# A change to a kernel

A Trainium2 kernel in Tile. Each change is traced through the code before it is run; then its result is given, and at the end why.

## The inputs

From the reference program:

~~~python
D_MODEL = 1024
BATCH = 1
SEQ = 1024
DEPTH = 1
MEM_LEN = 256
RET_HEADS = 8
RET_DK = 64
RET_DV = 64
RET_CHUNK = 128
RET_WIDTH = RET_HEADS * RET_DV
RET_THETA_BASE = 10000.0
DIFF_HEADS = 4
DIFF_DQK = 64
DIFF_DV = 2 * DIFF_DQK
DIFF_WIDTH = DIFF_HEADS * DIFF_DV
Q_BLOCK = 128
MIX_WIDTH = RET_WIDTH + DIFF_WIDTH
RET_QK_COLS = RET_HEADS * RET_DK
DIFF_QK_COLS = DIFF_HEADS * 2 * DIFF_DQK
IN_SIZES = (RET_QK_COLS, RET_QK_COLS, RET_WIDTH, RET_WIDTH, DIFF_QK_COLS, DIFF_QK_COLS, DIFF_WIDTH)
IN_COLS = 2 * RET_QK_COLS + 2 * RET_WIDTH + 2 * DIFF_QK_COLS + DIFF_WIDTH
XATTN_HEADS = 4
XATTN_DH = D_MODEL // XATTN_HEADS
FFN_HIDDEN = -(-(8 * D_MODEL) // (3 * 256)) * 256
EPS = 1e-6
kernel_name = "hymba_retention_diffattn_memxattn_swiglu"
_drawn_inputs = setup_inputs
def setup_inputs(seed: int = 0) -> dict:
    key = jax.random.key(seed)
    ks = jax.random.split(key, 24)
    f32 = jnp.float32
    def w(k, shape, fan_in):
        return jax.random.normal(k, shape, f32) * (fan_in ** -0.5)
    def gain(k, shape):
        return 1.0 + 0.02 * jax.random.normal(k, shape, f32)
    L = DEPTH
    return {
        "x": jax.random.normal(ks[0], (BATCH, SEQ, D_MODEL), f32),
        "mem": jax.random.normal(ks[1], (BATCH, MEM_LEN, D_MODEL), f32),
        "norm_mix": gain(ks[2], (L, D_MODEL)),
        "w_in": w(ks[3], (L, D_MODEL, IN_COLS), D_MODEL),
        "diff_q_gain": gain(ks[4], (L, DIFF_DQK)),
        "diff_k_gain": gain(ks[5], (L, DIFF_DQK)),
        "diff_lambda": 0.1 * jax.random.normal(ks[6], (L, 4, DIFF_DQK), f32),
        "diff_subln": gain(ks[7], (L, DIFF_DV)),
        "group_scale": gain(ks[8], (L, MIX_WIDTH)),
        "w_out": w(ks[9], (L, MIX_WIDTH, D_MODEL), MIX_WIDTH),
        "norm_x": gain(ks[10], (L, D_MODEL)),
        "norm_mem": gain(ks[11], (L, D_MODEL)),
        "xq": w(ks[12], (L, D_MODEL, D_MODEL), D_MODEL),
        "xkv": w(ks[13], (L, D_MODEL, 2 * D_MODEL), D_MODEL),
        "xq_gain": gain(ks[14], (L, XATTN_DH)),
        "xk_gain": gain(ks[15], (L, XATTN_DH)),
        "xo": w(ks[16], (L, D_MODEL, D_MODEL), D_MODEL),
        "norm_ffn": gain(ks[17], (L, D_MODEL)),
        "w_gate": w(ks[18], (L, D_MODEL, FFN_HIDDEN), D_MODEL),
        "w_up": w(ks[19], (L, D_MODEL, FFN_HIDDEN), D_MODEL),
        "w_down": w(ks[20], (L, FFN_HIDDEN, D_MODEL), FFN_HIDDEN),
    }
def setup_inputs(seed=0):
    import zlib
    import numpy as np
    out = dict(_drawn_inputs(seed))
    spreads = {}
    factors = {'diff_q_gain': 6.183,
     'diff_k_gain': 5.316,
     'diff_subln': 5.216,
     'group_scale': 4.805,
     'norm_x': 8.0,
     'norm_mem': 8.0,
     'xq_gain': 8.0,
     'xk_gain': 8.0,
     'norm_ffn': 13.698}
    for name, (base, spread) in spreads.items():
        noise = np.random.default_rng([zlib.crc32(name.encode()), seed]).standard_normal(out[name].shape)
        drawn = base * np.exp(spread * noise) if base else spread * noise
        out[name] = __import__('jax').numpy.asarray(drawn.astype(out[name].dtype))
    for name, factor in factors.items():
        out[name] = (out[name] * factor).astype(out[name].dtype)
    return out
~~~

## The kernel

This version passes the check below.

~~~python
from contextlib import ExitStack
import numpy as np
import concourse.bacc as bacc
import concourse.bass as bass
import concourse.tile as tile
from concourse import bass_utils, mybir
F32 = mybir.dt.float32
F32R = mybir.dt.float32r
I32 = mybir.dt.int32
AF = mybir.ActivationFunctionType
ALU = mybir.AluOpType
AX = mybir.AxisListType
P = 128
S = 1024
D = 1024
NT = 8
KB = 8
M = 256
HID = 2816
NH = HID // P
EPS = 1e-6
MAGIC = 0x5F3759DF
FFN_CHUNKS = [4, 4, 4, 4, 4, 2]
G_MIX, G_MEM, G_GS, G_SUB, G_DQ, G_DK, G_XQ, G_XK = 0, 8, 16, 24, 25, 26, 27, 29
NG = 31
U_RET, U_DIF, U_OUT, U_KV, U_XQ, U_XO, U_GU, U_DN = 0, 16, 28, 36, 52, 60, 68, 112
NU = 134
NW, NST, NT4, NH1, NH5, LEAD = 11, 3, 6, 12, 8, 4
TC = {}
def body(ctx, tc, a, out):
    nc = tc.nc
    ve, sc, gp, sp = nc.vector, nc.scalar, nc.gpsimd, nc.sync
    class pe:
        @staticmethod
        def matmul(*args, **kw):
            return tc.keep_in_program_order(nc.tensor.matmul(*args, **kw))
        @staticmethod
        def transpose(*args, **kw):
            return tc.keep_in_program_order(nc.tensor.transpose(*args, **kw))
    cp = ctx.enter_context(tc.tile_pool(name="const", bufs=1))
    big = ctx.enter_context(tc.tile_pool(name="big", bufs=2))
    stp = ctx.enter_context(tc.tile_pool(name="stp", bufs=NST))
    up = ctx.enter_context(tc.tile_pool(name="up", bufs=NW))
    kvp = ctx.enter_context(tc.tile_pool(name="kvp", bufs=2))
    tp4 = ctx.enter_context(tc.tile_pool(name="tp4", bufs=NT4))
    sm = ctx.enter_context(tc.tile_pool(name="sm", bufs=2))
    drp = ctx.enter_context(tc.tile_pool(name="drp", bufs=1, space=bass.MemoryType.DRAM))
    ps_mm = ctx.enter_context(tc.tile_pool(name="ps_mm", bufs=2, space=bass.MemoryType.PSUM))
    ps_s = ctx.enter_context(tc.tile_pool(name="ps_s", bufs=2, space=bass.MemoryType.PSUM))
    ps_ms = ctx.enter_context(tc.tile_pool(name="ps_ms", bufs=2, space=bass.MemoryType.PSUM))
    def t4(name, dt=F32):
        return tp4.tile([P, 1024], dt, tag="t4", name=name)
    def kv8(name, dt=F32):
        return kvp.tile([P, 2, 1024], dt, tag="kv", name=name)
    def mm(name):
        return ps_mm.tile([P, 512], F32, tag="mm", name=name)
    def ms(name):
        return ps_ms.tile([P, 512], F32, tag="ms", name=name)
    def s2(name):
        return ps_s.tile([P, 1024], F32, tag="S", name=name)
    def small(n, tag, name):
        return sm.tile([P, n], F32, tag=tag, name=name)
    def bc(ap, n):
        return ap.unsqueeze(2).broadcast_to([ap.shape[0], ap.shape[1], n])
    def low(eng, dst, src, hi):
        eng.tensor_tensor(out=dst, in0=src, in1=hi.bitcast(F32), op=ALU.subtract)
    def raw(name):
        return stp.tile([P, 1024], F32, tag="st", name=name)
    def unit(i, name, eng=None, pool=None, heng=None, stage=raw):
        st = stage(f"st_{name}")
        sp.dma_start(st, a["w"][i])
        hi, lo = ((pool or up).tile([P, 1024], F32R, tag="w", name=f"u{x}_{name}") for x in "hl")
        if heng is None:
            sc.copy(hi, st)
        else:
            heng.tensor_copy(hi, st)
        low(eng or gp, lo, st, hi)
        return hi, lo
    def mm3(ps, pairs, start=True, stop=True):
        n = len(pairs)
        for i, ((lh, ll), (rh, rl)) in enumerate(pairs):
            pe.matmul(ps, lh, rh, start=start and i == 0, stop=False)
            pe.matmul(ps, lh, rl, start=False, stop=False)
            pe.matmul(ps, ll, rh, start=False, stop=stop and i == n - 1)
    def mmf(ps, pairs):
        n = len(pairs)
        for i, (l, r) in enumerate(pairs):
            pe.matmul(ps, l, r, start=i == 0, stop=i == n - 1)
    def rsqrt(ss, n, mean, name):
        xh = small(32, "rs_x", f"rx_{name}")[:, :n]
        y = small(32, "rs_y", f"ry_{name}")[:, :n]
        w = small(32, "rs_w", f"rw_{name}")[:, :n]
        ve.tensor_scalar(out=ss, in0=ss, scalar1=mean, scalar2=EPS, op0=ALU.mult, op1=ALU.add)
        ve.tensor_scalar(out=xh, in0=ss, scalar1=-0.5, scalar2=None, op0=ALU.mult)
        ve.tensor_scalar(out=y.bitcast(I32), in0=ss.bitcast(I32), scalar1=1, scalar2=None,
                         op0=ALU.logical_shift_right)
        ve.tensor_scalar(out=y.bitcast(I32), in0=y.bitcast(I32), scalar1=-1, scalar2=MAGIC,
                         op0=ALU.mult, op1=ALU.add)
        for it in range(3):
            ve.tensor_tensor(out=w, in0=y, in1=y, op=ALU.mult)
            ve.tensor_tensor(out=w, in0=w, in1=xh, op=ALU.mult)
            dst = ss if it == 2 else y
            ve.scalar_tensor_tensor(out=dst, in0=w, scalar=1.5, in1=y, op0=ALU.add, op1=ALU.mult)
    def halves(name):
        return [big.tile([P, KB, 2, 512], F32R, tag="A", name=f"{name}{h}") for h in range(2)]
    def tok(hv, k, t):
        ap = hv[t // 4]
        o = (t % 4) * P
        return ap[:, k, 0, o:o + P], ap[:, k, 1, o:o + P]
    p1 = ExitStack()
    c1 = p1.enter_context(tc.tile_pool(name="c1", bufs=1))
    h1p = p1.enter_context(tc.tile_pool(name="h1p", bufs=NH1))
    h5p = p1.enter_context(tc.tile_pool(name="h5p", bufs=NH5))
    uqp = p1.enter_context(tc.tile_pool(name="uqp", bufs=2))
    t4p = p1.enter_context(tc.tile_pool(name="t4p", bufs=3))
    def h1(name, dt=F32):
        return h1p.tile([P, 256], dt, tag="h1", name=name)
    def t4b(name):
        return t4p.tile([P, 1024], F32, tag="t4b", name=name)
    def h5(name):
        return h5p.tile([P, P], F32, tag="h5", name=name)
    def const(pool, name, shape, eng=gp):
        t = pool.tile(list(shape), F32, tag=name, name=name)
        eng.dma_start(t, a[name])
        return t
    gains = const(cp, "gains", (P, NG), eng=sc)
    xT = halves("xT")
    order = [("d", 0), ("r", 0), ("d", 1), ("r", 1), ("d", 2), ("r", 2), ("d", 3), ("r", 3)]
    def load_group(kind, g):
        if kind == "r":
            return [unit(U_RET + 4 * g + i, f"r{g}_{i}") for i in range(4)]
        return [unit(U_DIF + 3 * g + i, f"d{g}_{i}", pool=uqp if i == 0 else up) for i in range(3)]
    def load_xT(q, j):
        st = raw(f"xs{q}_{j}")
        s3 = st.rearrange("p (k t) -> p k t", k=4)
        sp.dma_start(s3, a["xT"][:, 4 * j:4 * j + 4, 256 * q:256 * q + 256])
        hv, o = xT[q // 2], 256 * (q % 2)
        for i in range(4):
            k = 4 * j + i
            g = gains[:, G_MIX + k:G_MIX + k + 1]
            sc.activation(hv[:, k, 0, o:o + 256], s3[:, i], AF.Copy, scale=g)
            ve.scalar_tensor_tensor(out=hv[:, k, 1, o:o + 256], in0=s3[:, i], scalar=g,
                                    in1=hv[:, k, 0, o:o + 256].bitcast(F32), op0=ALU.mult, op1=ALU.subtract)
    rstd = cp.tile([P, NT], F32, tag="rstd", name="rstd")
    rstd2 = cp.tile([P, NT], F32, tag="rstd2", name="rstd2")
    def token_norm(q):
        for t in (2 * q, 2 * q + 1):
            xt = t4(f"x_{t}")
            sp.dma_start(xt, a["x"][t])
            sc.activation(xt, xt, AF.Square, accum_out=rstd[:, t:t + 1])
        sl = rstd[:, 2 * q:2 * q + 2]
        with tc.high_priority():
            rsqrt(sl, 2, 1.0 / D, f"x{q}")
        ve.tensor_tensor(out=rstd2[:, 2 * q:2 * q + 2], in0=sl, in1=sl, op=ALU.mult)
        for t in (2 * q, 2 * q + 1):
            gp.tensor_scalar(out=tab[:, t], in0=tab[:, t], scalar1=rstd[:, t:t + 1], scalar2=None, op0=ALU.mult)
    w0 = [unit(U_DIF, "d0_0", eng=ve, pool=uqp)]
    load_xT(0, 0)
    load_xT(0, 1)
    w0 += [unit(U_DIF + i, f"d0_{i}", eng=(ve, gp)[i - 1], heng=ve, stage=t4) for i in (1, 2)]
    ones = const(cp, "ones", (P, 3))
    ident = const(cp, "ident", (P, P))
    tab = const(c1, "tab", (P, NT, 2, 32))
    causal = const(c1, "causal", (P, P))
    zeta = const(c1, "zeta", (P, 8))
    token_norm(0)
    for q in range(1, 4):
        load_xT(q, 0)
        load_xT(q, 1)
        token_norm(q)
    lam_t = t4("lam_t")
    lamv = lam_t[:, 0:256].rearrange("p (a d) -> p a d", a=4)
    gp.dma_start(lamv, a["lamv"])
    lp = lam_t[:, 256:384].rearrange("p (a d) -> p a d", a=2)
    lsum = small(2, "lsum", "lsum")
    neglam = cp.tile([P, 1], F32, tag="neglam", name="neglam")
    ve.tensor_tensor(out=lp, in0=lamv[:, 0::2, :], in1=lamv[:, 1::2, :], op=ALU.mult)
    ve.tensor_reduce(out=lsum, in_=lp, axis=AX.X, op=ALU.add)
    sc.activation(lsum, lsum, AF.Exp)
    ve.tensor_tensor(out=neglam, in0=lsum[:, 1:2], in1=lsum[:, 0:1], op=ALU.subtract)
    ve.tensor_scalar(out=neglam, in0=neglam, scalar1=-0.2, scalar2=None, op0=ALU.add)
    gx = cp.tile([P, 11], F32, tag="gx", name="gx")
    ve.tensor_scalar(out=gx[:, 0:4], in0=gains[:, G_GS:G_GS + 4], scalar1=0.5, scalar2=None, op0=ALU.mult)
    ve.tensor_scalar(out=gx[:, 4:8], in0=gains[:, G_GS + 4:G_GS + 8], scalar1=gains[:, G_SUB:G_SUB + 1],
                     scalar2=0.8, op0=ALU.mult, op1=ALU.mult)
    ve.tensor_scalar(out=gx[:, 8:9], in0=gains[:, G_DK:G_DK + 1], scalar1=0.125, scalar2=None, op0=ALU.mult)
    ve.tensor_scalar(out=gx[:, 9:11], in0=gains[:, G_XK:G_XK + 2], scalar1=1.0 / 16, scalar2=None, op0=ALU.mult)
    ve.tensor_tensor(out=gx[:, 9:11], in0=gx[:, 9:11], in1=gains[:, G_XQ:G_XQ + 2], op=ALU.mult)
    Rs = []
    for i in range(2):
        r = c1.tile([P, P], F32, tag=f"R{i}", name=f"R{i}")
        gp.memset(r, 0.0)
        Rs.append(r)
    mix_d = drp.tile([KB, P, S], F32, tag="mix", name="mix_d")
    mixT = [None, None]
    def to_mix(om, kb, gain):
        mx = []
        def half(h, last):
            pt = ms(f"mt_{kb}_{h}")
            for t in range(4):
                pe.transpose(pt[:, t * P:t * P + P], om[:, (4 * h + t) * P:(4 * h + t + 1) * P], ident)
            if last:
                sc.activation(mixT[h][:, kb, 0, :], pt, AF.Copy, scale=gain)
                ve.scalar_tensor_tensor(out=mixT[h][:, kb, 1, :], in0=pt, scalar=gain,
                                        in1=mixT[h][:, kb, 0, :].bitcast(F32), op0=ALU.mult, op1=ALU.subtract)
                return
            if h == 0:
                mx.append(t4(f"mx{kb}"))
            sc.activation(mx[0][:, 512 * h:512 * h + 512], pt, AF.Copy, scale=gain)
            if h == 1:
                sp.dma_start(mix_d[kb], mx[0])
        return [lambda last: half(0, last), lambda last: half(1, last)]
    log_g = np.log1p(-(2.0 ** (-5.0 - np.arange(8))))
    pend2, pend3 = [], []
    def cols(u, k, n, o=0, w=None):
        kk = 1024 // n
        b = n * (k % kk) + o
        w = n if w is None else w
        hi, lo = u[k // kk]
        return hi[:, b:b + w], lo[:, b:b + w]
    class Ret:
        def __init__(self, g, w):
            self.g, self.w = g, w
            self.msk = c1.tile([P, 2, P], F32, tag="msk", bufs=2, name=f"msk{g}")
            gp.dma_start(self.msk, a["msk"][:, g])
            self.xi = c1.tile([P, P], F32, tag="xi", bufs=2, name=f"xi{g}")
            gp.dma_start(self.xi, a["xi"][:, g])
            self.o, self.rg = t4b(f"ro{g}"), t4b(f"rg{g}")
            self.st = {}
        def gemm(self, t, i):
            if i == 0:
                self.ps = mm(f"g_r{self.g}_{t}")
            g, ps = self.g, self.ps
            mm3(ps, [(tok(xT, k, t), cols(self.w, k, 512)) for k in (2 * i, 2 * i + 1)], start=i == 0, stop=i == 3)
            if i < 3:
                return
            A, B, qk, v = (h1(f"r{x}{g}_{t}") for x in "ABqv")
            v = v[:, 0:P]
            self.st[t] = qk, v
            r32 = lambda ap: ap.rearrange("p (a b) -> p a b", b=32)
            src = r32(ps[:, 0:256])
            cosb = tab[:, t, 0:1, :].broadcast_to([P, 8, 32])
            sinb = tab[:, t, 1:2, :].broadcast_to([P, 8, 32])
            A, B, dst = r32(A), r32(B), r32(qk)
            ve.tensor_tensor(out=A, in0=src, in1=cosb, op=ALU.mult)
            ve.tensor_tensor(out=B, in0=src, in1=sinb, op=ALU.mult)
            gp.tensor_tensor(out=dst[:, 0::2, :], in0=A[:, 0::2, :], in1=B[:, 1::2, :], op=ALU.subtract)
            gp.tensor_tensor(out=dst[:, 1::2, :], in0=A[:, 1::2, :], in1=B[:, 0::2, :], op=ALU.add)
            sc.activation(v, ps[:, 256:384], AF.Copy, scale=rstd[:, t:t + 1])
            sc.activation(self.rg[:, t * P:t * P + P], ps[:, 384:512], AF.Copy, scale=rstd[:, t:t + 1])
        def e1(self, n):
            pass
        e3 = e1
        def m1(self, n):
            qk, v = self.st[n]
            nm = f"{self.g}_{n}"
            tp = ms(f"rt{nm}")
            pe.transpose(tp[:, 0:128], qk[:, 0:128], ident)
            pe.transpose(tp[:, 128:256], qk[:, 128:256], ident)
            self.qT, self.kT = h5(f"rqT{nm}"), h5(f"rkT{nm}")
            ve.tensor_tensor(out=self.qT, in0=tp[:, 0:128], in1=self.xi, op=ALU.mult)
            sc.copy(self.kT, tp[:, 128:256])
            if n < NT - 1:
                self.kz = h5(f"rkz{nm}")
                gp.tensor_tensor(out=self.kz.rearrange("p (h d) -> p h d", h=2),
                                 in0=qk[:, 128:256].rearrange("p (h d) -> p h d", h=2),
                                 in1=bc(zeta[:, 2 * self.g:2 * self.g + 2], 64), op=ALU.mult)
            pend2.append(lambda: self.m2(n))
            pend3.append(lambda: self.m3(n))
        def m2(self, n):
            nm = f"{self.g}_{n}"
            qk, v = self.st[n]
            self.sk = sk = s2(f"rsk{nm}")
            for h in range(2):
                q = slice(64 * h, 64 * h + 64)
                pe.matmul(sk[:, 512 * h:512 * h + P], self.kT[q, :], self.qT[q, :], start=True, stop=True)
            if n < NT - 1:
                pe.matmul(sk[:, 128:256], self.kz, v, start=True, stop=True)
            self.scm = h1(f"rsc{nm}").rearrange("p (h c) -> p h c", h=2)
            ve.tensor_tensor(out=self.scm, in0=sk.rearrange("p (h c) -> p h c", h=2)[:, :, 0:P], in1=self.msk,
                             op=ALU.mult)
        def m3(self, n):
            g = self.g
            qk, v = self.st.pop(n)
            sk = self.sk
            ops = ms(f"rop{g}_{n}")
            if n > 0:
                pe.matmul(ops[:, 0:128], self.qT, Rs[(n - 1) % 2], start=True, stop=False)
            for h in range(2):
                pe.matmul(ops[:, 64 * h:64 * h + 64], self.scm[:, h, :], v[:, 64 * h:64 * h + 64],
                          start=n == 0, stop=n == 0 or h == 1)
            if n < NT - 1:
                for h in range(2):
                    q = slice(64 * h, 64 * h + 64)
                    dst = Rs[n % 2][q, q]
                    kv = sk[q, 128 + 64 * h:192 + 64 * h]
                    if n == 0:
                        ve.tensor_copy(dst, kv)
                    else:
                        ve.scalar_tensor_tensor(out=dst, in0=Rs[(n - 1) % 2][q, q],
                                                scalar=float(np.exp(log_g[2 * g + h] * P)),
                                                in1=kv, op0=ALU.mult, op1=ALU.add)
            sc.copy(self.o[:, n * P:n * P + P], ops[:, 0:128])
            if n == NT - 1:
                self.finish()
        def finish(self):
            g, o, rg = self.g, self.o, self.rg
            ss = small(16, "ss16", f"rss{g}")
            p64 = lambda ap: ap.rearrange("p (a d) -> p a d", d=64)
            sqs = []
            def f0(last):
                sqs.append(t4(f"rsq{g}"))
                sc.activation(sqs[0], o, AF.Square)
                ve.tensor_reduce(out=ss, in_=p64(sqs[0]), axis=AX.X, op=ALU.add)
            def f1(last):
                sc.activation(sqs[0], rg, AF.Tanh, scale=0.5)
                rsqrt(ss, 16, 1.0 / 64, f"r{g}")
            def f2(last):
                ve.scalar_tensor_tensor(out=rg, in0=sqs[0], scalar=1.0, in1=rg, op0=ALU.add, op1=ALU.mult)
                gp.tensor_tensor(out=rg, in0=rg, in1=o, op=ALU.mult)
            def f3(last):
                ve.tensor_tensor(out=p64(o), in0=p64(rg), in1=bc(ss, 64), op=ALU.mult)
            fins.extend([f0, f1, f2, f3] + to_mix(o, g, gx[:, g:g + 1]))
    class Diff:
        def __init__(self, g, w):
            self.g, self.w = g, w
            self.kT = kv8(f"dkT{g}", F32R)
            self.kv = kvp.tile([P, NT, 2 * P], F32, tag="kv", name=f"dkv{g}")
            self.o = t4b(f"do{g}")
            self.q, self.ks, self.ss = {}, {}, {}
        def qgemm(self, p, i):
            w, g = self.w, self.g
            nm = f"{g}_{p}"
            if i == 0:
                self.psq = mm(f"q{nm}")
            ps = self.psq
            hv, o = xT[p // 2], 256 * (p % 2)
            mm3(ps[:, 0:256], [(cols(w[:1], k, 128), (hv[:, k, 0, o:o + 256], hv[:, k, 1, o:o + 256]))
                               for k in range(4 * i, 4 * i + 4)], start=i == 0, stop=i == 1)
            if i == 0:
                return
            gq = gains[:, G_DQ:G_DQ + 1]
            qh, ql, sq = h1(f"dqh{nm}", F32R), h1(f"dql{nm}", F32R), h1(f"dqs{nm}")
            sc.activation(qh, ps[:, 0:256], AF.Copy, scale=gq)
            sc.activation(sq, ps[:, 0:256], AF.Square)
            ve.scalar_tensor_tensor(out=ql, in0=ps[:, 0:256], scalar=gq, in1=qh.bitcast(F32),
                                    op0=ALU.mult, op1=ALU.subtract)
            self.q[p] = qh, ql, sq
        def kvgemm(self, t, k0, k1):
            if k0 == 0:
                self.ps = mm(f"kv{self.g}_{t}")
            mm3(self.ps[:, 0:256], [(tok(xT, k, t), cols(self.w[1:], k, 256)) for k in range(k0, k1)],
                start=k0 == 0, stop=k1 == KB)
        def gemm(self, t, i):
            if t % 2 == 0:
                if i < 2:
                    self.qgemm(t // 2, i)
                    return
                k0, k1 = 4 * (i - 2), 4 * (i - 1)
            else:
                k0, k1 = 2 * i, 2 * i + 2
            self.kvgemm(t, k0, k1)
            if i == 3:
                sc.activation(self.kv[:, t, :], self.ps[:, 0:256], AF.Copy, scale=rstd[:, t:t + 1])
                self.ks[t] = self.kv[:, t, 0:P]
        def e1(self, t):
            g = self.g
            nm = f"{g}_{t}"
            kn = self.ks[t]
            sp_ = ms(f"dss{nm}")
            pe.matmul(sp_[:, 0:2], self.q[t // 2][2][:, (t % 2) * P:(t % 2) * P + P], ones[:, 0:2],
                      start=True, stop=True)
            ss = sm.tile([P, 4], F32, tag="dss", bufs=6, name=f"dsm{nm}")
            self.ss[t] = ss
            sk = h5(f"dks{nm}")
            sc.activation(sk, kn, AF.Square)
            p64 = lambda ap: ap.rearrange("p (a d) -> p a d", d=64)
            ve.tensor_reduce(out=ss[:, 0:2], in_=p64(sk), axis=AX.X, op=ALU.add)
            ve.tensor_scalar(out=ss[:, 2:4], in0=sp_[:, 0:2], scalar1=rstd2[:, t:t + 1], scalar2=None, op0=ALU.mult)
            rsqrt(ss, 4, 1.0 / 64, f"d{nm}")
            ve.tensor_tensor(out=p64(kn), in0=p64(kn), in1=bc(ss[:, 0:2], 64), op=ALU.mult)
            ve.tensor_scalar(out=ss[:, 2:4], in0=ss[:, 2:4], scalar1=rstd[:, t:t + 1], scalar2=None, op0=ALU.mult)
        def e3(self, t):
            tp = ms(f"dkt{self.g}_{t}")
            pe.transpose(tp[:, 0:P], self.ks.pop(t), ident)
            dst = slice(P * t, P * t + P)
            gk = gx[:, 8:9]
            sc.activation(self.kT[:, 0, dst], tp[:, 0:P], AF.Copy, scale=gk)
            ve.scalar_tensor_tensor(out=self.kT[:, 1, dst], in0=tp[:, 0:P], scalar=gk,
                                    in1=self.kT[:, 0, dst].bitcast(F32), op0=ALU.mult, op1=ALU.subtract)
        def m1(self, i):
            g = self.g
            qh, ql, _ = self.q[i // 2]
            n = (i + 1) * P
            nm = f"{g}_{i}"
            e = i % 2
            rq = self.ss[i][:, 2:4]
            nmx, Z, rz, cf = (sm.tile([P, 2], F32, tag=x, bufs=3, name=f"{x}{nm}") for x in ("nmx", "Z", "rz", "cf"))
            pp = []
            for m in range(2):
                s = s2(f"s{nm}_{m}")
                q = slice(64 * m, 64 * m + 64)
                lq = (qh[q, e * P:e * P + P], ql[q, e * P:e * P + P])
                for c0 in range(0, n, 512):
                    c1_ = min(n, c0 + 512)
                    mm3(s[:, c0:c1_], [(lq, (self.kT[q, 0, c0:c1_], self.kT[q, 1, c0:c1_]))])
                ve.tensor_tensor(out=s[:, n - P:n], in0=s[:, n - P:n], in1=causal, op=ALU.add)
                ve.tensor_reduce(out=nmx[:, m:m + 1], in_=s[:, :n], axis=AX.X, op=ALU.max, negate=True)
                ve.tensor_tensor(out=nmx[:, m:m + 1], in0=nmx[:, m:m + 1], in1=rq[:, m:m + 1], op=ALU.mult)
                pt = t4(f"p{nm}_{m}")
                sc.activation(pt[:, :n], s[:, :n], AF.Exp, bias=nmx[:, m:m + 1], scale=rq[:, m:m + 1],
                              accum_out=Z[:, m:m + 1])
                pp.append(pt)
            ve.reciprocal(rz, Z)
            ve.scalar_tensor_tensor(out=cf[:, 0:1], in0=Z[:, 0:1], scalar=neglam, in1=rz[:, 1:2],
                                    op0=ALU.mult, op1=ALU.mult)
            p0, p1_ = pp
            ve.scalar_tensor_tensor(out=p0[:, :n], in0=p1_[:, :n], scalar=cf[:, 0:1], in1=p0[:, :n],
                                    op0=ALU.mult, op1=ALU.add)
            late2.append(lambda: self.m2(i, p0))
            late3.append(lambda: self.m3(i, rz))
        def m2(self, i, p0):
            nm = f"{self.g}_{i}"
            self.aT = t4(f"aT{nm}")
            for b in range(0, i + 1, 4):
                tp = ms(f"pt{nm}_{b}")
                nb = min(4, i + 1 - b)
                for j in range(nb):
                    pe.transpose(tp[:, j * P:j * P + P], p0[:, (b + j) * P:(b + j + 1) * P], ident)
                dst = self.aT[:, b * P:(b + nb) * P]
                if (b // 4 + i) % 2:
                    sc.copy(dst, tp[:, :nb * P])
                else:
                    ve.tensor_copy(dst, tp[:, :nb * P])
        def m3(self, i, rz):
            av = ms(f"av{self.g}_{i}")
            mmf(av[:, :P], [(self.aT[:, j * P:j * P + P], self.kv[:, j, P:2 * P]) for j in range(i + 1)])
            sc.activation(self.o[:, i * P:i * P + P], av[:, :P], AF.Copy, scale=rz[:, 0:1])
            if i == NT - 1:
                self.finish()
        def finish(self):
            g, o = self.g, self.o
            ss = small(16, "ss16", f"doss{g}")[:, :8]
            def f0(last):
                sq = t4(f"dosq{g}")
                sc.activation(sq, o, AF.Square)
                ve.tensor_reduce(out=ss, in_=sq.rearrange("p (a d) -> p a d", d=P), axis=AX.X, op=ALU.add)
            def f1(last):
                rsqrt(ss, 8, 1.0 / P, f"do{g}")
            def f2(last):
                o3 = o.rearrange("p (a d) -> p a d", d=P)
                ve.tensor_tensor(out=o3, in0=o3, in1=bc(ss, P), op=ALU.mult)
            fins.extend([f0, f1, f2] + to_mix(o, 4 + g, gx[:, 4 + g:5 + g]))
    class Mem:
        def __init__(self):
            self.h, self.l = ([t4(f"memT{x}{i}", F32R) for i in range(2)] for x in "hl")
            for j in range(2):
                st = raw(f"memTs{j}")
                sp.dma_start(st, a["memT"][:, 4 * j:4 * j + 4, :].rearrange("p k t -> p (k t)"))
                for i in range(4):
                    k = 4 * j + i
                    gm = gains[:, G_MEM + k:G_MEM + k + 1]
                    sl = slice(256 * i, 256 * i + 256)
                    sc.activation(self.h[j][:, sl], st[:, sl], AF.Copy, scale=gm)
                    ve.scalar_tensor_tensor(out=self.l[j][:, sl], in0=st[:, sl], scalar=gm,
                                            in1=self.h[j][:, sl].bitcast(F32), op0=ALU.mult, op1=ALU.subtract)
            self.rm = cp.tile([P, 2], F32, tag="rm", name="rm")
            for t in range(2):
                mt = t4(f"mem{t}")
                sp.dma_start(mt, a["mem"][t])
                sc.activation(mt, mt, AF.Square, accum_out=self.rm[:, t:t + 1])
            rsqrt(self.rm, 2, 1.0 / D, "m")
            self.kn = kv8("kn")
            self.vx = kv8("vx")
            self.ssk = small(8, "ssk", "ssk")
            self.u = {}
        def load(self, c):
            if c < 8:
                self.u[c] = [unit(U_KV + 2 * c + i, f"kv{c}_{i}", eng=ve if i else gp) for i in range(2)]
        def gemm(self, c, i):
            t, h = divmod(i, 2)
            if i == 0:
                self.load(c + 2)
            if h == 0:
                self.ps = mm(f"xkv_{c}_{t}")
            ps = self.ps
            b = lambda k: slice(256 * (k % 4) + t * P, 256 * (k % 4) + t * P + P)
            mm3(ps[:, 0:256], [((self.h[k // 4][:, b(k)], self.l[k // 4][:, b(k)]), cols(self.u[c], k, 256))
                               for k in range(4 * h, 4 * h + 4)], start=h == 0, stop=h == 1)
            if h == 0:
                return
            dst = (self.kn if c < 4 else self.vx)[:, t, 256 * (c % 4):256 * (c % 4) + 256]
            sc.activation(dst, ps[:, 0:256], AF.Copy, scale=self.rm[:, t:t + 1])
            if c < 4:
                sq = h1(f"ksq{c}_{t}")
                sc.activation(sq, dst, AF.Square, accum_out=self.ssk[:, 4 * t + c:4 * t + c + 1])
            if t == 0:
                return
            load_mix(c)
            if c == 3:
                rsqrt(self.ssk, 8, 1.0 / 256, "kx")
                for j in range(2):
                    k3 = self.kn[:, j].rearrange("p (h d) -> p h d", d=256)
                    ve.tensor_tensor(out=k3, in0=k3, in1=bc(self.ssk[:, 4 * j:4 * j + 4], 256), op=ALU.mult)
    fins, late2, late3 = [], [], []
    objs, ws = {}, {0: w0}
    mem = None
    def item(n):
        if n >= 64:
            return mem, n - 64
        gi = n // NT
        if gi not in objs:
            kind, g = order[gi]
            objs[gi] = (Ret if kind == "r" else Diff)(g, ws[gi])
            if gi + 1 < len(order):
                ws[gi + 1] = load_group(*order[gi + 1])
        return objs[gi], n % NT
    def call(name, n):
        if 0 <= n < 64:
            o, t = item(n)
            getattr(o, name)(t)
    def gemm(n, parts=range(4)):
        for i in parts:
            o, t = item(n)
            o.gemm(t, i)
    kord = [g + (4 if kind == "d" else 0) for kind, g in order]
    def load_mix(i):
        if i >= len(kord) - 1:
            return
        kb = kord[i]
        st = raw(f"mixs{kb}")
        sp.dma_start(st, mix_d[kb])
        for h in range(2):
            sl = slice(512 * h, 512 * h + 512)
            sc.copy(mixT[h][:, kb, 0, :], st[:, sl])
            low(ve, mixT[h][:, kb, 1, :], st[:, sl], mixT[h][:, kb, 0, :])
    def run_fin(last=False):
        if fins:
            fins.pop(0)(last)
    def drain(lst):
        todo = list(lst)
        lst.clear()
        for f in todo:
            f()
    for n in range(LEAD):
        gemm(n, (0, 1))
        if n == LEAD - 1:
            call("e1", n - 3)
            gemm(n, (2,))
            call("e1", n - 2)
            gemm(n, (3,))
            call("e1", n - 1)
        else:
            gemm(n, (2, 3))
    for n in range(64):
        if n + LEAD == 64:
            mixT[:] = halves("mix")
        if n == 60:
            mem = Mem()
            mem.load(0)
            mem.load(1)
        pend2[:], pend3[:] = late2, late3
        late2.clear()
        late3.clear()
        if n:
            call("m1", n)
            gemm(n + LEAD, (0,))
            call("e1", n + LEAD - 1)
            gemm(n + LEAD, (1,))
            call("e3", n + LEAD - 2)
            drain(pend2)
        else:
            gemm(LEAD, (0, 1))
            call("e3", 0)
            call("e1", LEAD - 1)
            call("e3", 1)
            call("m1", 0)
            call("e3", 2)
        gemm(n + LEAD, (2,))
        run_fin()
        gemm(n + LEAD, (3,))
        drain(pend3)
    while len(fins) > 2:
        run_fin(True)
    for n in range(64 + LEAD, 72):
        gemm(n)
        if n > 64 + LEAD:
            run_fin(True)
    kn, vx = mem.kn, mem.vx
    p1.close()
    bp = ctx.enter_context(tc.tile_pool(name="bp", bufs=1))
    xr = bp.tile([P, NT, D], F32, tag="B", name="xr")
    xnp = ctx.enter_context(tc.tile_pool(name="xnp", bufs=2))
    def add_res(t, c, ps):
        sl = xr[:, t, 512 * c:512 * c + 512]
        ve.tensor_tensor(out=sl, in0=ps, in1=sl, op=ALU.add)
    def normed(dst, t, grow, name):
        sq = t4(f"sq_{name}")
        r = small(1, "rn", f"r_{name}")
        sc.activation(sq, xr[:, t, :], AF.Square, accum_out=r)
        rsqrt(r, 1, 1.0 / D, name)
        xn = xnp.tile([P, 1024], F32, tag="xn", name=f"xn_{name}")
        ve.scalar_tensor_tensor(out=xn, in0=xr[:, t, :], scalar=r, in1=grow, op0=ALU.mult, op1=ALU.mult)
        def fin():
            pt = s2(f"tr_{name}")
            for k in range(KB):
                pe.transpose(pt[:, k * P:k * P + P], xn[:, k * P:k * P + P], ident)
            hv, o = dst[t // 4], (t % 4) * P
            p3 = pt.rearrange("p (k t) -> p k t", t=P)
            sc.copy(hv[:, :, 0, o:o + P], p3)
            low(ve, hv[:, :, 1, o:o + P], p3, hv[:, :, 0, o:o + P])
        return fin
    def gain_row(name):
        g = t4(name)
        sp.dma_start(g, a[name])
        return g
    grow = gain_row("g_x")
    hT = [None, None]
    mend = []
    def put(dst, name, t):
        if t % 4 == 0:
            dst[t // 4] = big.tile([P, KB, 2, 512], F32R, tag="A", name=f"{name}{t // 4}")
    for c in range(2):
        u = [unit(U_OUT + 4 * c + i, f"wo{c}_{i}", eng=ve if i % 2 else gp) for i in range(4)]
        for t in range(NT):
            ps = mm(f"wo_{c}_{t}")
            mm3(ps, [(tok(mixT, k, t), cols(u, k, 512)) for k in kord])
            xt = t4(f"xres_{c}_{t}")[:, 0:512]
            sp.dma_start(xt, a["x"][t][:, 512 * c:512 * c + 512])
            ve.tensor_tensor(out=xr[:, t, 512 * c:512 * c + 512], in0=ps, in1=xt, op=ALU.add)
            if len(mend) == 2:
                mend.pop(0)()
            if c == 1:
                put(hT, "hT", t)
                mend.append(normed(hT, t, grow, f"x{t}"))
    h3 = [None, None]
    hd = {}
    def head(h):
        uq = [unit(U_XQ + 2 * h + i, f"xq{h}_{i}") for i in range(2)]
        uo = [unit(U_XO + 2 * h + i, f"xo{h}_{i}") for i in range(2)]
        vh = tp4.tile([P, 2, 2, 256], F32R, tag="t4", name=f"xv{h}")
        vsl = vx[:, :, 256 * h:256 * h + 256]
        sc.copy(vh[:, :, 0, :], vsl)
        low(gp, vh[:, :, 1, :], vsl, vh[:, :, 0, :])
        hd[h] = [uq, uo, vh, None]
    def head_k(h):
        kT = tp4.tile([P, 2, 2, 256], F32R, tag="t4", name=f"xkT{h}")
        tp = ms(f"xkt{h}")
        for i in range(2):
            for t in range(2):
                pe.transpose(tp[:, i * 256 + t * P:i * 256 + t * P + P],
                             kn[:, t, 256 * h + i * P:256 * h + i * P + P], ident)
        for i in range(2):
            gk = gx[:, 9 + i:10 + i]
            sc.activation(kT[:, i, 0, :], tp[:, i * 256:i * 256 + 256], AF.Copy, scale=gk)
            ve.scalar_tensor_tensor(out=kT[:, i, 1, :], in0=tp[:, i * 256:i * 256 + 256], scalar=gk,
                                    in1=kT[:, i, 0, :].bitcast(F32), op0=ALU.mult, op1=ALU.subtract)
        hd[h][3] = kT
    def two(ap):
        return ap.rearrange("p (i t) -> p i t", i=2)
    def part2(name, src):
        t = tp4.tile([P, 2, 2, 256], F32R, tag="t4", name=name)
        sc.copy(t[:, :, 0, :], src)
        low(ve, t[:, :, 1, :], src, t[:, :, 0, :])
        return t
    st = {}
    def xG(n):
        h, p = divmod(n, 4)
        if p == 0:
            head(h)
        uq = hd[h][0]
        hv, o = hT[p // 2], 256 * (p % 2)
        ps = mm(f"xq{n}")
        for i in range(2):
            mm3(ps[:, 256 * i:256 * i + 256],
                [(cols(uq, k, 256, i * P, P), (hv[:, k, 0, o:o + 256], hv[:, k, 1, o:o + 256])) for k in range(KB)])
        sq = t4(f"xsq{n}")[:, 0:512]
        qT = part2(f"xqT{n}", two(ps))
        sc.activation(sq, ps, AF.Square)
        ve.tensor_tensor(out=sq[:, 0:256], in0=sq[:, 0:256], in1=sq[:, 256:512], op=ALU.add)
        st[n] = [qT, sq]
    def xS(n):
        h, p = divmod(n, 4)
        qT, sq = st[n]
        kT = hd[h][3]
        sp_ = ms(f"xss{n}")
        for e in range(2):
            pe.matmul(sp_[:, e:e + 1], sq[:, e * P:e * P + P], ones[:, 2:3], start=True, stop=True)
        rq = small(2, "rq", f"rq{n}")
        ve.tensor_copy(rq, sp_[:, 0:2])
        rsqrt(rq, 2, 1.0 / 256, f"q{n}")
        s = s2(f"xs{n}")
        for e in range(2):
            mm3(s[:, 256 * e:256 * e + 256],
                [((qT[:, i, 0, e * P:e * P + P], qT[:, i, 1, e * P:e * P + P]), (kT[:, i, 0, :], kT[:, i, 1, :]))
                 for i in range(2)])
        nmx, Z = small(2, "xnm", f"xm{n}"), small(2, "xZ", f"xZ{n}")
        ve.tensor_reduce(out=nmx, in_=two(s[:, 0:512]), axis=AX.X, op=ALU.max, negate=True)
        ve.tensor_tensor(out=nmx, in0=nmx, in1=rq, op=ALU.mult)
        pr = t4(f"xp{n}")[:, 0:512]
        for e in range(2):
            sc.activation(pr[:, 256 * e:256 * e + 256], s[:, 256 * e:256 * e + 256], AF.Exp,
                          bias=nmx[:, e:e + 1], scale=rq[:, e:e + 1], accum_out=Z[:, e:e + 1])
        ve.reciprocal(Z, Z)
        ve.tensor_tensor(out=two(pr), in0=two(pr), in1=bc(Z, 256), op=ALU.mult)
        st[n] = pr
    def xT_(n):
        pr = st[n]
        tp = ms(f"xpt{n}")
        for mt in range(2):
            for e in range(2):
                pe.transpose(tp[:, 256 * mt + e * P:256 * mt + e * P + P],
                             pr[:, 256 * e + mt * P:256 * e + mt * P + P], ident)
        st[n] = part2(f"xpT{n}", two(tp))
    def xO(n):
        pT, vh = st[n], hd[n // 4][2]
        ot = ms(f"xot{n}")
        for i in range(2):
            mm3(ot[:, 256 * i:256 * i + 256],
                [((vh[:, mt, 0, i * P:i * P + P], vh[:, mt, 1, i * P:i * P + P]), (pT[:, mt, 0, :], pT[:, mt, 1, :]))
                 for mt in range(2)])
        st[n] = part2(f"xoT{n}", two(ot))
    def xX(n, parts=range(4)):
        h, p = divmod(n, 4)
        oT, uo = st[n], hd[h][1]
        for e, c in [divmod(i, 2) for i in parts]:
            t = 2 * p + e
            ps = mm(f"xo{n}_{e}_{c}")
            mm3(ps, [((oT[:, i, 0, e * P:e * P + P], oT[:, i, 1, e * P:e * P + P]),
                      cols(uo[i:i + 1], 0, 1024, 512 * c, 512)) for i in range(2)])
            add_res(t, c, ps)
            if h == 3 and c == 1:
                put(h3, "h3T", t)
                mend.append(normed(h3, t, hd["g"], f"f{t}"))
    xG(0)
    mend.pop(0)()
    head_k(0)
    for n in range(15):
        old = list(mend)
        mend.clear()
        xS(n)
        xG(n + 1)
        if n == 11:
            hd["g"] = gain_row("g_ffn")
        xT_(n)
        drain(old)
        if n > 0:
            xX(n - 1)
        if n % 4 == 3:
            head_k(n // 4 + 1)
        xO(n)
    xS(15)
    old = list(mend)
    mend.clear()
    xX(14)
    xT_(15)
    drain(old)
    xO(15)
    j0 = 0
    for ci, cn in enumerate(FFN_CHUNKS):
        gts, ugs = [None] * cn, {}
        def gate_up(jj, h, mid=None):
            j = j0 + jj
            if h == 0:
                ugs[jj] = [unit(U_GU + 2 * j + i, f"gu{j}_{i}") for i in range(2)]
                if jj < 2:
                    kvt = kv8(f"gT{j}", F32R)
                    gts[jj] = (kvt[:, 0], kvt[:, 1])
                else:
                    gts[jj] = (t4(f"gTh{j}", F32R), t4(f"gTl{j}", F32R))
            ug, gt = ugs[jj], gts[jj]
            ps = s2(f"gu{j}_{h}")
            for i in range(2):
                if i and mid is not None:
                    mid()
                mm3(ps[:, 512 * i:512 * i + 512],
                    [(cols(ug[i:i + 1], k, P), (h3[h][:, k, 0, :], h3[h][:, k, 1, :])) for k in range(KB)])
            sl = t4(f"sl{j}_{h}")[:, 0:512]
            hs = slice(512 * h, 512 * h + 512)
            sc.activation(sl, ps[:, 0:512], AF.Silu)
            ve.tensor_tensor(out=sl, in0=ps[:, 512:1024], in1=sl, op=ALU.mult)
            sc.copy(gt[0][:, hs], sl)
            low(gp, gt[1][:, hs], sl, gt[0][:, hs])
        if ci == 0:
            gate_up(0, 0)
            xX(15)
            mend.pop(0)()
            mend.pop(0)()
            gate_up(1, 0, lambda: drain(mend))
            gate_up(0, 1)
            gate_up(1, 1)
        for jj in range(0 if ci else 2, cn):
            gate_up(jj, 0)
            gate_up(jj, 1)
        wd = [unit(U_DN + j0 + i, f"dn{j0 + i}") for i in range(cn)]
        for t in range(NT):
            for c in range(2):
                ps = mm(f"dn{ci}_{t}_{c}")
                mm3(ps, [((gts[i][0][:, t * P:t * P + P], gts[i][1][:, t * P:t * P + P]),
                          cols(wd[i:i + 1], 0, 1024, 512 * c, 512))
                         for i in range(cn)])
                add_res(t, c, ps)
                if ci == len(FFN_CHUNKS) - 1:
                    sp.dma_start(out[t][:, 512 * c:512 * c + 512], xr[:, t, 512 * c:512 * c + 512])
        j0 += cn
def consts():
    f = np.float32
    half = 32
    inv = f(1.0) / (f(10000.0) ** np.linspace(0.0, 1.0, half, dtype=f))
    ang = np.arange(S, dtype=f)[:, None] * inv.astype(f)[None, :]
    tab = np.stack([np.cos(ang.astype(np.float64)), np.sin(ang.astype(np.float64))], axis=1)
    tab = tab.reshape(NT, P, 2, half).transpose(1, 0, 2, 3)
    log_g = np.log1p(-(2.0 ** (-5.0 - np.arange(8))))
    i = np.arange(P)
    xi = np.exp(log_g[:, None] * (i + 1.0))
    xi = np.repeat(xi.reshape(4, 2, 1, P), 64, axis=2).reshape(4, P, P).transpose(1, 0, 2)
    zeta = (np.exp(log_g[:, None] * (127.0 - i)) / 8).T
    msk = np.where(i[None, :, None] <= i[None, None, :], np.exp(-log_g[:, None, None] * (i[None, :, None] + 1.0)), 0.0) / 8
    msk = msk.reshape(4, 2, P, P).transpose(2, 0, 1, 3)
    causal = np.where(i[None, :] <= i[:, None], 0.0, -1e30)
    ones = np.stack([i < 64, i >= 64, i >= 0], axis=1)
    r = {"tab": tab, "xi": xi, "zeta": zeta, "msk": msk, "ident": np.eye(P), "causal": causal, "ones": ones}
    return {k: np.ascontiguousarray(v, dtype=f) for k, v in r.items()}
def layout(x, mem, norm_mix, w_in, diff_q_gain, diff_k_gain, diff_lambda, diff_subln, group_scale, w_out,
           norm_x, norm_mem, xq, xkv, xq_gain, xk_gain, xo, norm_ffn, w_gate, w_up, w_down):
    r = consts()
    x = x[0]
    mem = mem[0]
    r["x"] = x.reshape(NT, P, D)
    r["xT"] = x.T.reshape(KB, P, S).transpose(1, 0, 2)
    r["mem"] = mem.reshape(2, P, D)
    r["memT"] = mem.T.reshape(KB, P, M).transpose(1, 0, 2)
    w = w_in[0]
    cut = lambda o, c, i: w[:, o + c * i:o + c * i + c]
    def units(m):
        n = m.shape[1]
        kk = 1024 // n
        return m.reshape(KB // kk, kk, P, n).transpose(0, 2, 1, 3).reshape(KB // kk, P, 1024)
    u = []
    for g in range(4):
        u.append(units(np.concatenate([cut(512 * s, 128, g) for s in range(4)], axis=1)))
    for g in range(4):
        u.append(units(cut(2048, 128, g)))
        u.append(units(np.concatenate([cut(2560, 128, g), cut(3072, 128, g)], axis=1)))
    for c in range(2):
        u.append(units(w_out[0][:, 512 * c:512 * c + 512]))
    for c in range(8):
        u.append(units(xkv[0][:, 256 * c:256 * c + 256]))
    for c in range(4):
        u.append(units(xq[0][:, 256 * c:256 * c + 256]))
    u.append(xo[0].reshape(KB, P, D))
    for j in range(NH):
        for m in (w_gate[0], w_up[0]):
            u.append(units(m[:, j * P:j * P + P]))
    u.append(w_down[0].reshape(NH, P, D))
    r["w"] = np.concatenate(u)
    assert r["w"].shape == (NU, P, 1024)
    col = lambda v: v.reshape(-1, P).T
    dup = lambda v: np.concatenate([v, v])[:, None]
    r["gains"] = np.concatenate([col(norm_mix[0]), col(norm_mem[0]), col(group_scale[0]), col(diff_subln[0]),
                                 dup(diff_q_gain[0]), dup(diff_k_gain[0]), col(xq_gain[0]), col(xk_gain[0])], axis=1)
    r["g_x"] = np.broadcast_to(norm_x[0], (P, D))
    r["g_ffn"] = np.broadcast_to(norm_ffn[0], (P, D))
    r["lamv"] = np.broadcast_to(diff_lambda[0][None], (P, 4, 64))
    return {k: np.ascontiguousarray(v) for k, v in r.items()}
def build(arrays):
    nc = bacc.Bacc("TRN2", target_bir_lowering=False, num_devices=1)
    aps = {k: nc.dram_tensor(f"in_{k}_dram", v.shape, mybir.dt.from_np(v.dtype), kind="ExternalInput").ap()
           for k, v in arrays.items()}
    out = nc.dram_tensor("out_0_dram", (NT, P, D), F32, kind="ExternalOutput").ap()
    with tile.TileContext(nc, **TC) as tc:
        with ExitStack() as ctx:
            body(ctx, tc, aps, out)
    return nc
def kernel(**inputs):
    arrays = layout(**{k: np.asarray(v) for k, v in inputs.items()})
    nc = build(arrays)
    if not nc.is_finalized():
        nc.finalize()
    feed = {f"in_{k}_dram": v for k, v in arrays.items()}
    r = bass_utils.run_bass_kernel_spmd(nc, [feed], core_ids=[0])
    return r.results[0]["out_0_dram"].reshape(1, S, D)
~~~

## The check

Each version is built for the chip and then run in the instruction-level simulator with its race detector on. The run must end, and the outputs must be finite and agree with the reference within bounds. A version can fail by a data race, a semaphore race, a deadlock, NaN or inf, wrong values, a read of memory that it has not written, or a refusal by the build. The simulator fills memory that was never written with NaN and refuses most reads of bytes that still belong to an earlier tile. Tile gives a tile its slot at its first write; tiles of one tag take their slots in the order in which the code first writes them, while other ready work may be reordered; a deadlock over slots is found when the kernel is built.

## Change 1, to the kernel above

~~~diff
--- before.py
+++ after.py
@@ -130,11 +130,14 @@
         if kind == "r":
             return [unit(U_RET + 4 * g + i, f"r{g}_{i}") for i in range(4)]
         return [unit(U_DIF + 3 * g + i, f"d{g}_{i}", pool=uqp if i == 0 else up) for i in range(3)]
-    def load_xT(q, j):
-        st = raw(f"xs{q}_{j}")
+    sqs = {}
+    def load_xT(q, j, stage):
+        st = stage(f"xs{q}_{j}")
         s3 = st.rearrange("p (k t) -> p k t", k=4)
         sp.dma_start(s3, a["xT"][:, 4 * j:4 * j + 4, 256 * q:256 * q + 256])
         hv, o = xT[q // 2], 256 * (q % 2)
+        sqs[q, j] = t4b(f"xsq{q}_{j}")
+        gp.tensor_tensor(out=sqs[q, j], in0=st, in1=st, op=ALU.mult)
         for i in range(4):
             k = 4 * j + i
             g = gains[:, G_MIX + k:G_MIX + k + 1]
@@ -144,30 +147,30 @@
     rstd = cp.tile([P, NT], F32, tag="rstd", name="rstd")
     rstd2 = cp.tile([P, NT], F32, tag="rstd2", name="rstd2")
     def token_norm(q):
-        for t in (2 * q, 2 * q + 1):
-            xt = t4(f"x_{t}")
-            sp.dma_start(xt, a["x"][t])
-            sc.activation(xt, xt, AF.Square, accum_out=rstd[:, t:t + 1])
+        ps = ms(f"xn{q}")
+        for e in range(2):
+            for k in range(KB):
+                o = 256 * (k % 4) + e * P
+                pe.matmul(ps[:, e:e + 1], sqs[q, k // 4][:, o:o + P], ones[:, 2:3], start=k == 0, stop=k == KB - 1)
         sl = rstd[:, 2 * q:2 * q + 2]
         with tc.high_priority():
+            ve.tensor_copy(sl, ps[:, 0:2])
             rsqrt(sl, 2, 1.0 / D, f"x{q}")
         ve.tensor_tensor(out=rstd2[:, 2 * q:2 * q + 2], in0=sl, in1=sl, op=ALU.mult)
         for t in (2 * q, 2 * q + 1):
             gp.tensor_scalar(out=tab[:, t], in0=tab[:, t], scalar1=rstd[:, t:t + 1], scalar2=None, op0=ALU.mult)
     w0 = [unit(U_DIF, "d0_0", eng=ve, pool=uqp)]
-    load_xT(0, 0)
-    load_xT(0, 1)
-    w0 += [unit(U_DIF + i, f"d0_{i}", eng=(ve, gp)[i - 1], heng=ve, stage=t4) for i in (1, 2)]
-    ones = const(cp, "ones", (P, 3))
-    ident = const(cp, "ident", (P, P))
-    tab = const(c1, "tab", (P, NT, 2, 32))
-    causal = const(c1, "causal", (P, P))
-    zeta = const(c1, "zeta", (P, 8))
-    token_norm(0)
+    ones = const(cp, "ones", (P, 3), eng=sc)
+    load_xT(0, 0, raw)
+    load_xT(0, 1, raw)
+    w0 += [unit(U_DIF + i, f"d0_{i}", eng=ve, heng=ve, stage=t4) for i in (1, 2)]
+    ident = const(cp, "ident", (P, P), eng=sc)
+    tab = const(c1, "tab", (P, NT, 2, 32), eng=sc)
+    causal = const(c1, "causal", (P, P), eng=sc)
+    zeta = const(c1, "zeta", (P, 8), eng=sc)
     for q in range(1, 4):
-        load_xT(q, 0)
-        load_xT(q, 1)
-        token_norm(q)
+        load_xT(q, 0, t4 if q < 3 else raw)
+        load_xT(q, 1, t4 if q < 3 else raw)
     lam_t = t4("lam_t")
     lamv = lam_t[:, 0:256].rearrange("p (a d) -> p a d", a=4)
     gp.dma_start(lamv, a["lamv"])
@@ -544,6 +547,8 @@
             f()
     for n in range(LEAD):
         gemm(n, (0, 1))
+        if n % 2 == 0:
+            token_norm(n // 2)
         if n == LEAD - 1:
             call("e1", n - 3)
             gemm(n, (2,))
@@ -562,6 +567,8 @@
         pend2[:], pend3[:] = late2, late3
         late2.clear()
         late3.clear()
+        if n + LEAD in (4, 6):
+            token_norm((n + LEAD) // 2)
         if n:
             call("m1", n)
             gemm(n + LEAD, (0,))
~~~

### Trace

1. The hunks, in order.
 - `load_xT` gains `stage`. It allocates `sqs[q, j]` from tag "t4b" (3 slots, 4 KiB per partition each), and gpsimd squares the whole stage into it.
 - `token_norm` drops the load of `a["x"]` and the ScalarE `Square` with `accum_out`. It uses 16 matmuls against `ones[:, 2:3]` into an `ms` bank, then a VectorE copy into `rstd`.
 - The prologue moves the constants to the scalar queue and loads `ones` earlier. `d0_2`'s low part moves to VectorE. xs1 and xs2 are staged in tag "t4", xs0 and xs3 in tag "st".
 - The four `token_norm` calls move: LEAD loop n=0 and n=2, then main loop n=0 and n=2.

2. Values. The stage holds `k t` with k=4, t=256, and partitions carry the feature index inside block k. For q=1, k=5, e=1 the slice is `sqs[1, 1][:, 384:512]`, which is feature block 5, tokens 384 to 511, or t=3. The matmul computes lhsT.T @ rhs, so `ps[:, e:e+1]` is a sum over 128 features per token, accumulated over 8 blocks. `ones` column 2 comes from `i >= 0`, so it is all ones. The square is of the raw stage, before the gain, as the old `Square` was. `rsqrt(sl, 2, 1.0 / D, ...)` still divides by 1024. The values agree to fp32 rounding.

3. PSUM flags. Columns 0 and 1 share one bank. Does the second group's `start` spoil column 0? The Trainium skill's PSUM page states that a first matmul clears bits over the bank, not data, and that only interleaved open groups suffer. The loop finishes e=0 at k=7 before e=1 starts, and `keep_in_program_order` fixes that order. Column 0 keeps its sum.

4. Operand legality. `gp.tensor_tensor(out=sqs[q, j], in0=st, in1=st, ...)` touches SBUF only, so GpSimd's lack of PSUM access is respected. `ve.tensor_copy(sl, ps[:, 0:2])` reads 4-byte PSUM into SBUF. The matmul has the F32 128x128 by 128x1 form already used in `xS`. The DMAs on `sc` are plain copies.

5. Is every `rstd` column written before it is read? LEAD n=0 runs `gemm(0, (0, 1))`, which for Diff is `qgemm(0, 0)` and `qgemm(0, 1)`; neither reads `rstd`. Then `token_norm(0)` writes columns 0 and 1, before the `kv` activation at i=3. At n=2 the first two parts are again `qgemm`; `token_norm(1)` then covers columns 2 and 3. The `e1` calls at n=3 read `rstd2` 0 to 2. Main n=0 runs `token_norm(2)` ahead of `gemm(4)`, and n=2 runs `token_norm(3)` ahead of `gemm(6)`. n=1 uses t=5, covered by q=2. `tab` is scaled for all t by n=2, and its first reader is Ret at `gemm(8)`, n=4. No reader precedes its writer.

6. Tag "t4b": eight squares on 3 slots, written in code order ahead of `do0`. The first three are (0,0), (0,1), (1,0).
 - (1,1) and (2,0) need `token_norm(0)`. PE has only `gemm(0, (0, 1))` before it, which needs xT quarter 0 and `w0[0]`.
 - (2,1) and (3,0) need `token_norm(1)`, whose own inputs are (1,0) and (1,1). PE work before it: gemms 0, 1 and `qgemm(1)`, on quarters 0 and 1.
 - (3,1) and `do0` need `token_norm(2)`, which reads (2,0) and (2,1), both already placed. PE before it: gemm 3 and `e1` 0 to 2.
 - `do0` is first written by `m3(0)` at main n=1, when (3,0) and (3,1) hold two slots. It takes the third.
 - `token_norm(3)` at n=2 frees both. `rg0` arrives at n=4.
 No square waits on a reader that PE order places behind that same square.

7. Do the stages close a cycle with step 6? Tag "t4" has 6 slots: st_d0_1, st_d0_2, xs1_0, xs1_1, xs2_0, xs2_1 fill them exactly. `lam_t` is seventh and takes st_d0_1's slot once VectorE has split it. `m1(0)`'s tiles need st_d0_2 and xs1_0; xs1_0's square is the third "t4b" tile, so it never waits. xs2_1 is freed after `token_norm(1)`. Tag "st" has 3: st_d0_0, xs0_0, xs0_1, then xs3_0, xs3_1, then the r0 stages. xs3_1 is held until main n=0, leaving slots for r0, which `gemm(8)` needs only at n=4. The reads of xs3 that build xT are on ScalarE and VectorE, independent of the delayed square.

8. Engine order on gpsimd. Squares blocked on slots sit ahead in the code of `lamv`'s DMA, whose VectorE readers precede `token_norm(0)`'s copy. Literal code order on every engine would make a loop: (3,1) waits for `token_norm(2)`, behind gemms whose `mm` bank waits for `rstd`. However, a write without a slot is not ready work, so `lamv` and the high-priority copy may be placed first. The weight split on PE's early path no longer uses gpsimd: `eng=ve, heng=ve` for d0_1 and d0_2, and `eng=ve` for d0_0.

9. Tags "mm" and "ms". The sequence q0, kv0, kv1, q1, kv2 on 2 banks: kv0's release needs `rstd[:, 0:1]`, whose matmuls are before kv0 on PE. kv2's need `token_norm(1)`, also before it. In "ms", xn0 and xn1 precede the `dss` tiles and are freed by one VectorE copy.

10. The r0 units need 8 "w" tiles beside d0's 4 on 11 slots. The last low part waits for `gemm(7)` at n=3, and nothing up to `token_norm(3)` needs it. No pool changes its size, so the space is unchanged.

11. Names. `sqs = {}` in `body` is distinct from the local `sqs = []` in `Ret.finish`. `t4b` and `ms` are defined before their use. All `load_xT` calls pass `stage`.

12. Weighing. No fault stands. The riskiest access is the write of `sqs[3, 1]` on the third recycling of "t4b". It is closed by `if n + LEAD in (4, 6)`, which places the freeing matmuls before `gemm(4)` and before `do0`'s first write. The remaining doubt is a slot deadlock depending on scheduling as in step 8. The forecast is a pass.

Verdict before the run: it passes the check (chance of passing: 86 in 100).

### Result

The version passed the check.

## Why change 1 passed

A near version read memory that it had not written, or went out of bounds:

~~~text
RuntimeError: Attempt to read data for sbuf tensor rstd_106 (id: 9) accessed memory that's uninitialized
~~~

From that version to this one:

~~~diff
--- before.py
+++ after.py
@@ -548,4 +548,6 @@
     for n in range(LEAD):
         gemm(n, (0, 1))
+        if n % 2 == 0:
+            token_norm(n // 2)
         if n == LEAD - 1:
             call("e1", n - 3)
@@ -556,6 +558,4 @@
         else:
             gemm(n, (2, 3))
-        if n % 2 == 0:
-            token_norm(n // 2)
     for n in range(64):
         if n + LEAD == 64:
@@ -568,4 +568,6 @@
         late2.clear()
         late3.clear()
+        if n + LEAD in (4, 6):
+            token_norm((n + LEAD) // 2)
         if n:
             call("m1", n)
@@ -582,6 +584,4 @@
             call("m1", 0)
             call("e3", 2)
-        if n in (0, 2):
-            token_norm(2 + n // 2)
         gemm(n + LEAD, (2,))
         run_fin()
~~~

The easiest place to break was the first read of `rstd`. Until this change every column was filled in the prologue. Now column 0 must be ready for `sc.activation(self.kv[:, t, :], self.ps[:, 0:256], AF.Copy, scale=rstd[:, t:t + 1])`, which `Diff.gemm` issues at `i == 3`. Inside `for n in range(LEAD)` the line `token_norm(n // 2)` stands after `gemm(n, (0, 1))`. For even t those parts are only `qgemm`, which does not read `rstd`. So columns 0 and 1 are written at n=0 and columns 2 and 3 at n=2, each before parts 2 and 3.

The near version placed that call after `gemm(n, (2, 3))`. At n=0 the activation then came in the code before anything wrote `rstd`, so no dependency on a writer could hold it back. The message names `rstd_106` as uninitialized; the reader is likely that activation, since the message gives no instruction.

The main-loop calls moved as well, but in both versions they precede parts 2 and 3 of `gemm(4)` and `gemm(6)`, so they are not the fault. The rule comes from the code and the message: Tile orders a read after a write that the code has already issued, and the simulator refuses a read of unwritten bytes such as this one.

On a chip. No chip run of this version is shown, and a pass in the simulator leaves that open.

The trace in hindsight. The forecast was right. Step 5 decided it: it ran LEAD n=0 and n=2, saw that the parts before `token_norm` are `qgemm` only, and set each column's writer before the kv activation at `i == 3`. That is the order whose reversal failed in the near version. The recounts hold: eight squares on 3 "t4b" slots, six stages filling "t4", and 12 "w" tiles wanted on 11 slots. One count in step 12 is off: `sqs[3, 1]` is the third tile of its "t4b" slot, so that is the second recycling, not the third. Step 6 also leaves the kv parts of gemm 2 out of the PE work before `token_norm(2)`. Neither slip changes the outcome. The slot doubt of steps 8 and 12 rested on how ready work is reordered; the build and run settle it for the checker. Step 12 named the write of `sqs[3, 1]` as the riskiest access, while the near run failed at the read that step 5 covers.

To carry over. When a statistic's computation moves from a prologue into a pipelined loop, find the first part of each iteration that reads each column and check that the write stands before that part in the code, not merely in the same iteration.
